# A change to a kernel

A Trainium2 kernel in raw Bass. Each change is traced through the code before it is run; then its result is given, and at the end why.

## The inputs

From the reference program:

~~~python
D_MODEL = 2048
BATCH = 1
SEQ = 512
DEPTH = 2
N_MIXERS = 4
MIX_WIDTH = D_MODEL
GROUP_WIDTH = MIX_WIDTH // N_MIXERS
HEAD_DIM = 128
N_HEADS = GROUP_WIDTH // HEAD_DIM
GLA_DK = HEAD_DIM // 2
GLA_DV = HEAD_DIM
GLA_RANK = 16
GLA_GATE_NORM = 16.0
GLA_CHUNK = 64
SWA_KV_HEADS = N_HEADS // 2
SWA_WINDOW = 128
DIFF_DQK = HEAD_DIM // 2
DIFF_BLOCK = 128
GDN_CONV = 4
GDN_CHUNK = 64
NORM_EPS = 1e-6
PROJ_SIZES = (
    N_HEADS * GLA_DK, N_HEADS * GLA_DK, N_HEADS * GLA_DV, GLA_RANK, GROUP_WIDTH,
    N_HEADS * HEAD_DIM, SWA_KV_HEADS * HEAD_DIM, SWA_KV_HEADS * HEAD_DIM, GROUP_WIDTH,
    N_HEADS * 2 * DIFF_DQK, N_HEADS * 2 * DIFF_DQK, N_HEADS * HEAD_DIM, GROUP_WIDTH,
    3 * GROUP_WIDTH, N_HEADS, N_HEADS, GROUP_WIDTH,
)
PROJ_WIDTH = 7192
kernel_name = "hybrid_parallel_heads_gla_swa_diff_gdn"
_drawn_inputs = setup_inputs
def setup_inputs(seed: int = 0) -> dict:
    key = jax.random.key(seed)
    ks = jax.random.split(key, 20)
    f32 = jnp.float32
    nrm = lambda k, shape: jax.random.normal(k, shape, f32)
    dt = jnp.exp(jax.random.uniform(ks[17], (DEPTH, N_HEADS), f32) * (math.log(0.1) - math.log(0.001)) + math.log(0.001))
    return {
        'x': nrm(ks[0], (BATCH, SEQ, D_MODEL)),
        'norm_g': 1.0 + 0.02 * nrm(ks[1], (DEPTH, D_MODEL)),
        'w_in': nrm(ks[2], (DEPTH, D_MODEL, PROJ_WIDTH)) * D_MODEL ** -0.5,
        'w_out': nrm(ks[3], (DEPTH, MIX_WIDTH, D_MODEL)) * MIX_WIDTH ** -0.5,
        'gla_w_lr2': nrm(ks[4], (DEPTH, GLA_RANK, N_HEADS * GLA_DK)) * GLA_RANK ** -0.5,
        'gla_b_lr2': 0.1 * nrm(ks[5], (DEPTH, N_HEADS * GLA_DK)),
        'gla_norm_g': 1.0 + 0.02 * nrm(ks[6], (DEPTH, GLA_DV)),
        'swa_q_norm_g': 1.0 + 0.02 * nrm(ks[7], (DEPTH, HEAD_DIM)),
        'swa_k_norm_g': 1.0 + 0.02 * nrm(ks[8], (DEPTH, HEAD_DIM)),
        'swa_sinks': nrm(ks[9], (DEPTH, N_HEADS)),
        'diff_q_norm_g': 1.0 + 0.02 * nrm(ks[10], (DEPTH, DIFF_DQK)),
        'diff_k_norm_g': 1.0 + 0.02 * nrm(ks[11], (DEPTH, DIFF_DQK)),
        'diff_lambda': 0.1 * nrm(ks[12], (DEPTH, 4, DIFF_DQK)),
        'diff_subln_g': 1.0 + 0.02 * nrm(ks[13], (DEPTH, HEAD_DIM)),
        'gdn_conv_w': nrm(ks[14], (DEPTH, GDN_CONV, 3 * GROUP_WIDTH)) * GDN_CONV ** -0.5,
        'gdn_A_log': jnp.log(jax.random.uniform(ks[15], (DEPTH, N_HEADS), f32, 1.0, 16.0)),
        'gdn_dt_bias': dt + jnp.log(-jnp.expm1(-dt)),
        'gdn_norm_g': 1.0 + 0.02 * nrm(ks[16], (DEPTH, HEAD_DIM)),
    }
def setup_inputs(seed=0):
    import zlib
    import numpy as np
    out = dict(_drawn_inputs(seed))
    spreads = {}
    factors = {'gla_b_lr2': 3.2,
     'gla_norm_g': 6.782,
     'swa_q_norm_g': 8.0,
     'swa_k_norm_g': 8.0,
     'diff_q_norm_g': 8.0,
     'diff_k_norm_g': 8.0,
     'diff_lambda': 4.35,
     'diff_subln_g': 8.0,
     'gdn_norm_g': 7.168,
     'swa_sinks': 64.0}
    for name, (base, spread) in spreads.items():
        noise = np.random.default_rng([zlib.crc32(name.encode()), seed]).standard_normal(out[name].shape)
        drawn = base * np.exp(spread * noise) if base else spread * noise
        out[name] = __import__('jax').numpy.asarray(drawn.astype(out[name].dtype))
    for name, factor in factors.items():
        out[name] = (out[name] * factor).astype(out[name].dtype)
    return out
~~~

## The kernel

This version passes the check below. Parts that the changes do not touch are left out, as marked.

~~~python
import math
from contextlib import ExitStack
import concourse.bass as bass
import numpy as np
from concourse import mybir
F32 = mybir.dt.float32
F32R = mybir.dt.float32r
U8 = mybir.dt.uint8
ALU = mybir.AluOpType
ACT = mybir.ActivationFunctionType
AX = mybir.AxisListType
P = 128
DEPTH, SEQ, D_MODEL = 2, 512, 2048
TILES = SEQ // P
KT = D_MODEL // P
GW = 512
HEADS, HD, DK = 4, 128, 64
CH = 64
RANK = 16
# ... lines 20 to 36 left out
SM = 32
SMALL_ROWS = P - 8
SLOT = dict(dq=4, dk=5, dv=8, dz=3, bz=4, az=5, aq=6, av=7, bq=11, bkv=9, cq=3, ck=11, cv=12, cz=5)
# ... lines 40 to 42 left out
GDN_STAGES = dict(dz=4, bz=10, az=10, aq=9, av=9)
CONV = dict(dq=10, dk=11, dv=12)
XSLOT = 6
X_PIECES = [range(0, 1), range(1, 2), range(2, 4), range(4, 6), range(6, 8), range(8, 12), range(12, 16)]
EARLY_X = 5
PC = dict(norm=0, y=16, gq_b=32, gk_b=33, gq_c=34, gk_c=35, conv=36)
# ... lines 49 to 56 stand in the diff
        self.sem, self.steps, self.before = sem, steps, before
        self.place = {s: i + 1 for i, s in enumerate(steps)}
        assert len(self.place) == len(steps)
        self.given = 0
    def at(self, layer, step):
        return layer * len(self.steps) + (self.before + self.place[step])
    def before_layer(self, layer):
        return layer * len(self.steps) + self.before
    def one(self, step):
        assert self.steps[self.given % len(self.steps)] == step, (self.steps[self.given % len(self.steps)], step)
        self.given += 1
        return 1
# ... lines 69 to 74 left out
H = range(HEADS)
# ... lines 76 to 98 left out
def gdn_dve():
    y = "y0 y1 y2 y3".split()
    out = ["0.kn", "1.kn"] + [f"{t}.dx{h}" for t in (0, 1) for h in H]
    for u in TWOS:
# ... lines 103 to 116 left out
        out += [f"{b}.{x}" for x in "rn0 rn1 rn2 rn qs".split()] + [f"{a}.redo", f"{a}.mo"] + ([f"{a+2}.kn"] if u + 1 < len(TWOS) else []) + [f"{b}.w"]
        out += [f"{a}.{x}" for x in y] + ([f"{b}.s{x}" for x in ("0", "1", "2", "")] if b < TILES - 1 else [])
        out += [f"{b}.o"] + ([f"{b+2}.dx{h}" for h in H] + [f"{b+2}.kn"] if u + 1 < len(TWOS) else [])
    return out + [f"{TILES-1}.{x}" for x in ["redo", "mo"] + y]
QUADS = range(P // BLK)
# ... lines 122 to 142 stand in the diff
    out = []
    for t in T:
        out += ([f"{t-1}.pv"] if t else []) + [f"{t}.{x}" for x in "s0 s1 pt0 pt1".split()]
# ... lines 146 to 167 left out
def dif_act():
    out = []
    for t in reversed(T):
        old = [f"{t+1}.lno", f"{t+1}.ro"] if t < TILES - 1 else []
# ... lines 172 to 178 left out
def dif_dve():
    out = []
    for t in reversed(T):
        redo, y = ([f"{t+1}.redo"], [f"{t+1}.y{h}" for h in H]) if t < TILES - 1 else ([], [])
# ... lines 183 to 193 left out
def hybrid_trunk(nc, x, wstream, wsmall, pcol, prow, wlr, cf, masks, out, rows, hops):
    ctx = ExitStack()
    with ctx:
        def sb(name, shape, dt=F32):
            return ctx.enter_context(nc.sbuf_tensor(name, shape, dt))
        def sem(name):
            return ctx.enter_context(nc.semaphore(name))
        slots = sb("slots", [P, SLOTS, TILES, GW])
        actT_hi = sb("actT_hi", [P, KT, SEQ], F32R)
        actT_lo = sb("actT_lo", [P, KT, SEQ], F32R)
        w_raw = sb("w_raw", [P, RAW, 2, GW])
# ... lines 205 to 211 stand in the diff
        mask_sb = sb("mask_sb", [P, masks.shape[1] + P], U8)
        pcol_all = sb("pcol_all", [P, DEPTH, NPC])
        prow_all = sb("prow_all", [P, DEPTH, 12])
        neg_lam = sb("neg_lam", [P, DEPTH])
        wlr_sb = sb("wlr_sb", [P, HEADS * DK])
        smT = sb("smT", [P, SEQ])
# ... lines 218 to 226 left out
        def slot(n):
            return slots[:, n - FIRST_SLOT]
# ... lines 229 to 232 left out
        def pcv(l, i):
            return pcol_all[:, l, i:i + 1]
        def unit(n, k):
# ... lines 236 to 251 stand in the diff
            return ap.unsqueeze(2).broadcast_to([parts, ap.shape[1], n])
        acc = [ctx.enter_context(nc.psum_tensor(f"acc{i}", [P, GW], F32)) for i in range(4)]
        banks = ctx.enter_context(nc.psum_tensor("mix", [P, 4, GW], F32))
        mix = [banks[:, i] for i in range(4)]
        mh = [m.rearrange("p (h c) -> p h c", h=HEADS) for m in mix]
# ... lines 257 to 263 left out
        X2_by_r = slot(13)[:, 2].rearrange("p (n r c) -> p r n c", n=4, r=2)
# ... lines 265 to 273 left out
        end_pt = mix[1][:, 256:512].rearrange("p (h c) -> p h c", h=HEADS)
        gs = [dict(ss=general[:, 0, 64 * i:64 * i + 8], lnk=general[:, 0, 64 * i + 8:64 * i + 12],
                   rk=general[:, 0, 64 * i + 12:64 * i + 16], irk=general[:, 0, 64 * i + 16:64 * i + 20],
                   nb=general[:, 0, 64 * i + 20:64 * i + 24], cq=general[:, 0, 64 * i + 24:64 * i + 28],
                   redo=general[:, 0, 64 * i + 28:64 * i + 32], mo=general[:, 0, 64 * i + 32:64 * i + 36])
# ... lines 279 to 290 stand in the diff
                 SB=s7[:, 0:1024].rearrange("p (h c) -> p h c", h=HEADS),
                 PT=s7[:, 1024:2048].rearrange("p (h c) -> p h c", h=HEADS))
        turned_piece = dict(k0=smT[:, 0:256], k1=smT[:, 256:512])
        RQ = general[:, 0].rearrange("p (g c) -> p g c", c=DK)
# ... lines 295 to 314 left out
        wlr_in, masks_in = sem("wlr_in"), sem("masks_in")
# ... lines 316 to 343 left out
        X_ACT = Steps(sem("x_act"), ["hi0", "hi1", "sq0", "sq1"] + [f"{s}{k}" for k in range(2, KT) for s in ("hi", "sq")])
# ... lines 345 to 353 left out
        S_ACT = Steps(sem("setup_act"), ["lnr", "rrow", "half", "eb", "aab", "ea", "la", "A", "L", "LT", "decs"] +
                      [f"yhi{k}" for k in range(3 * HEADS)] + ["yhiA", "yhiB"])
        S_DVE = Steps(sem("setup_dve"), ["smT", "xr", "turned", "ba", "b1", "beta", "nbeta", "av", "sp",
# ... lines 357 to 365 left out
        D_DVE = Steps(sem("gdn_dve"), gdn_dve())
        A_PE = Steps(sem("gla_pe"), gla_pe())
        A_ACT = Steps(sem("gla_act"), gla_act())
        A_DVE = Steps(sem("gla_dve"), ["zero_s", "zero_a", "upto"] + gla_dve())
# ... lines 370 to 373 left out
        Q_ACT = Steps(sem("scaled_act"), [f"q{t}" for t in T])
# ... lines 375 to 462 left out
        def _(pe):
# ... lines 464 to 467 left out
            def plain():
                pe.sem_inc(pe_passed, 1)
# ... lines 470 to 521 left out
            def gdn(l):
# ... lines 523 to 535 left out
                def act_at(step):
                    pe.wait_ge(D_ACT.sem, D_ACT.at(l, step))
# ... lines 538 to 541 left out
                for u in TWOS:
# ... lines 543 to 607 left out
                    yield
                    dve_at(f"{b}.w")
                    if b < TILES - 1:
                        products(b, 1, U["KE"][1], U["W"], "s")
# ... lines 612 to 633 stand in the diff
                        b, p = slice(DK * (h % 2), DK * (h % 2) + DK), h // 2
                        for j in range(2):
                            r = slice(CH * j, CH * j + CH)
# ... lines 637 to 643 stand in the diff
                for p in range(2):
                    for j in range(2):
                        for i in range(2):
                            r, c = slice(CH * j, CH * j + CH), slice(P * p + CH * j, P * p + CH * j + CH)
                            b, h = slice(DK * i, DK * i + DK), 2 * p + i
                            last = nc.tensor.matmul(mh[3 - i][r, h, r], V["QKT"][t % 2][b, 256 + c.start:256 + c.stop],
                                                    V["QKT"][t % 2][b, c], start=True, stop=True)
                last.then_inc(A_PE.sem, A_PE.one(f"{t}.a"))
                for h in H:
# ... lines 653 to 670 stand in the diff
                kv = slot(SLOT["bkv"])
                def values(t):
                    n = min(t, 1) + 1
# ... lines 674 to 686 left out
                else:
                    yield
                    pe.wait_ge(A_DVE.sem, A_DVE.at(l, f"{TILES-1}.y3"))
                yield
                if t == 0:
                    pe.wait_ge(G_ACT.sem, G_ACT.at(l, f"gq{HEADS-1}"))
# ... lines 693 to 703 stand in the diff
                yield
                yield
                for i in range(2):
# ... lines 707 to 714 left out
            def dif(l, t):
# ... lines 716 to 719 left out
                def long_scores(g):
# ... lines 721 to 724 left out
                    else:
                        pe.wait_ge(B_DVE.sem, B_DVE.at(l, f"{TILES-1}.y3"))
# ... lines 727 to 800 left out
                pe.wait_ge(X_DVE.sem, X_DVE.at(l, "g3"))
# ... lines 802 to 808 left out
            for l in range(DEPTH):
# ... lines 810 to 824 left out
                def decay_ready(k, l=l):
                    if k == 8:
                        pe.wait_ge(S_DVE.sem, S_DVE.at(l, "gA"))
                        gl = glog[:, :, :].rearrange("p t h -> p (t h)")
# ... lines 829 to 862 left out
        def _(act):
# ... lines 864 to 930 left out
            for l in range(DEPTH):
                act.dma_start(wlr_sb[:, :], wlr[l:l + 1].rearrange("a r n -> (a r) n")).then_inc(wlr_in, 16)
                x_scale(l)
                def conv_gate(c):
# ... lines 935 to 937 left out
                    for b in range(4):
                        act.wait_ge(acc_free, acc_free_after(l, q, b))
                        nc.scalar.activation(slot(CONV[c])[:, b], slot(SLOT[c])[:, b], ACT.Copy,
                                             scale=pcv(l, PC["conv"] + 4 * (4 * q + b) + 3)) \
# ... lines 942 to 954 left out
                    .then_inc(S_ACT.sem, S_ACT.one("half"))
                nc.scalar.activation(beta[:, :, :], small[:, :, 0:HEADS], ACT.Exp, scale=-1.0) \
                    .then_inc(S_ACT.sem, S_ACT.one("eb"))
                act.wait_ge(S_DVE.sem, S_DVE.at(l, "av"))
# ... lines 959 to 968 left out
                act.wait_ge(S_ACT.sem, S_ACT.at(l, "half"))
# ... lines 970 to 989 left out
                def gdn():
                    w = lambda st, step: act.wait_ge(st.sem, st.at(l, step))
                    s = lambda step: (D_ACT.sem, D_ACT.one(step))
                    def natural(t):
                        G = gs[t % 2]
# ... lines 995 to 1007 left out
                    for u in TWOS:
# ... lines 1009 to 1024 left out
                        for i in range(GAP):
                            yield
                            if u == 0 and i < TILES:
                                if i == 0:
                                    act.wait_ge(acc_free, acc_free_after(l, CHUNKS.index("dz"), 3))
                                nc.scalar.activation(slot(SLOT["bz"])[:, i], slot(SLOT["dz"])[:, i], ACT.Tanh) \
                                    .then_inc(*s(f"{i}.gate"))
                        w(D_DVE, f"u{u}.sum{SUBST[-1]}")
                        by_r = Y_blk.rearrange("p (n r) c -> p r n c", r=2)
                        for i in range(P // BLK):
                            for r in range(2):
                                to = CH * r + BLK * (i % 2)
# ... lines 1037 to 1061 left out
                        nc.scalar.activation(U["W"], U["QS"][0], ACT.Square).then_inc(*s(f"{a}.sqo"))
# ... lines 1063 to 1067 left out
                        nc.scalar.activation(U["W"], U["QS"][1], ACT.Square).then_inc(*s(f"{b}.sqo"))
                        yield
                delta = gdn()
                for c, n in GDN_STAGES.items():
                    for _ in range(n - 1):
                        next(delta)
                    if c == "bz":
                        act.wait_ge(D_DVE.sem, D_DVE.at(l, f"{TILES-1}.g3"))
                    if c == "aq":
                        act.wait_ge(D_DVE.sem, D_DVE.at(l, f"{TILES-1}.qk"))
# ... lines 1078 to 1084 left out
                out_scale(TILES - 1)
                def swa_inverse(c, r, width=HD):
                    act.wait_ge(G_DVE.sem, G_DVE.at(l, f"red{c}"))
                    nc.scalar.activation(r, r, ACT.Ln, bias=eps_t[:, :], scale=1.0 / width) \
# ... lines 1089 to 1107 stand in the diff
                    for m in ([t - 1] if t else []) + ([t] if t == TILES - 1 else []):
                        if m < t:
                            act.wait_ge(A_DVE.sem, A_DVE.at(l, f"{t}.at1"))
                        else:
                            act.wait_ge(A_PE.sem, A_PE.at(l, f"{m}.o"))
# ... lines 1113 to 1118 stand in the diff
                        act.wait_ge(A_ACT.sem, A_ACT.at(l, f"{m}.lno"))
                        nc.scalar.activation(sa, sa, ACT.Exp, scale=-0.5).then_inc(A_ACT.sem, A_ACT.one(f"{m}.ro"))
                    if CHUNKS[8 + t] == "bkv":
                        swa_inverse("q", rsb_q)
# ... lines 1123 to 1140 left out
                    if CHUNKS[8 + t] == "ck":
                        act.wait_ge(G_DVE.sem, G_DVE.at(l, "tc"))
                        act.dma_start(hops[l, 0], slot(SLOT["av"])).then_inc(hop_q_out, 16)
                    if CHUNKS[8 + t] == "bkv":
                        act.wait_ge(acc_free, acc_free_after(l, CHUNKS.index("bkv"), 3))
                        act.wait_ge(A_DVE.sem, A_DVE.at(l, f"{t}.ki"))
# ... lines 1147 to 1149 left out
                def y_hi(k):
                    act.wait_ge(kt_done, kt_value(l, IN_KTS - KT + k))
# ... lines 1152 to 1160 left out
                def squares(t):
                    s = lambda step: (N_ACT.sem, N_ACT.one(f"{t}.{step}"))
# ... lines 1163 to 1175 left out
                def hop_back(t):
                    act.wait_ge(hop_out, 32 * (TILES * l + t + 1))
                    for i, c in enumerate(("cq", "ck")):
                        for r in range(P // BLK):
                            to = (ws[:, :], slot(SLOT[c])[:, t])[i]
# ... lines 1181 to 1183 left out
                def scaled_q(t):
                    act.wait_ge(hop_q, 64 * (TILES * l + t + 1))
                    nc.scalar.activation(slot(SLOT["cq"])[:, t].rearrange("p (h b c) -> p h b c", h=HEADS, c=BLK),
                                         ws[:, :].rearrange("p (b h c) -> p h b c", h=HEADS, c=BLK), ACT.Copy,
                                         scale=pcv(l, PC["gq_c"])).then_inc(Q_ACT.sem, Q_ACT.one(f"q{t}"))
                act.wait_ge(acc_free, acc_free_after(l, CHUNKS.index("ck"), 3))
                act.wait_ge(A_DVE.sem, A_DVE.at(l, f"{TILES-1}.y3"))
# ... lines 1191 to 1250 left out
                for t in back:
# ... lines 1252 to 1276 left out
                    if t == 0:
# ... lines 1278 to 1280 left out
                        nc.scalar.activation(actT_hi[:, 3 * HEADS:KT, P:SEQ], Z["YT"], ACT.Copy,
                                             scale=pcv(l, PC["y"] + 3 * HEADS)) \
# ... lines 1283 to 1307 left out
        def _(dve):
            def plain():
                dve.sem_inc(dve_passed, 1)
# ... lines 1311 to 1363 left out
            def gate(St, l, t, Zs, tmp):
# ... lines 1365 to 1386 left out
            for l in range(DEPTH):
# ... lines 1388 to 1404 left out
                dve.tensor_tensor(smT[0:SMALL_ROWS, :], mix[0][0:SMALL_ROWS, :], rrow[0:SMALL_ROWS, :], ALU.mult).then_inc(*si("smT"))
# ... lines 1406 to 1460 left out
                dve.wait_ge(S_ACT.sem, S_ACT.at(l, "eb"))
# ... lines 1462 to 1466 left out
                av = small[:, :, HEADS:]
# ... lines 1468 to 1498 left out
                def gdn_mean(t):
                    G = gs[t % 2]
# ... lines 1501 to 1512 left out
                def sums_of(t):
                    G, x = gs[t % 2], t % 2
# ... lines 1515 to 1520 left out
                def q_sums(t):
                    G = gs[t % 2]
# ... lines 1523 to 1527 left out
                def gates_of(t):
                    G, x = gs[t % 2], t % 2
# ... lines 1530 to 1532 left out
                def gram(t):
                    G, x = gs[t % 2], t % 2
# ... lines 1535 to 1548 left out
                def old_state(t):
# ... lines 1550 to 1552 left out
                    for h in H:
                        dve.scalar_tensor_tensor(R[:, h], mh[2][:, h], decs[:, 0, t, h:h + 1], R[:, h],
                                                 ALU.mult, ALU.subtract).then_inc(*gi(f"{t}.{('rn0', 'rn1', 'rn2', 'rn')[h]}"))
                    gw(D_PE, f"{t}.qs")
                    dve.tensor_tensor(U["QS"][t % 2], mh[3], cols(decs[:, 0, t]), ALU.mult).then_inc(*gi(f"{t}.qs"))
                def new_values(t):
                    gw(D_PE, f"{t}.tr")
                    dve.tensor_tensor(U["W"], mh[0], cols(gs[t % 2]["nb"]), ALU.mult).then_inc(*gi(f"{t}.w"))
                def new_state(t):
                    gw(D_PE, f"{t}.s")
                    if t:
                        for h in H:
                            dve.scalar_tensor_tensor(U["S"][:, h], U["S"][:, h], decs[:, 2, t, h:h + 1], mh[1][:, h],
                                                     ALU.mult, ALU.add).then_inc(*gi(f"{t}.{('s0', 's1', 's2', 's')[h]}"))
                    else:
                        dve.tensor_copy(U["S"], mh[1]).then_inc(*gi(f"{t}.s"))
                def outputs(t):
                    gw(D_PE, f"{t}.o")
                    if t:
                        gw(D_DVE, f"{t}.qs")
                        dve.tensor_tensor(U["QS"][t % 2], mh[0], U["QS"][t % 2], ALU.add).then_inc(*gi(f"{t}.o"))
                    else:
                        dve.tensor_copy(U["QS"][0], mh[0]).then_inc(*gi(f"{t}.o"))
                def block_inverse(u):
# ... lines 1577 to 1583 left out
                    for i in SUBST:
# ... lines 1585 to 1589 left out
                        dve.tensor_tensor(part_blk[:, :, 0:n], row_blk[:, :, 0:n],
                                          N_blk[:, :, i:i + 1].broadcast_to([P, 8, n]), ALU.mult) \
                            .then_inc(*gi(f"u{u}.part{i}"))
# ... lines 1593 to 1601 left out
                for u in TWOS:
# ... lines 1603 to 1621 left out
                    else:
                        for t in T:
                            gate(D_DVE, l, t, slot(SLOT["dz"])[:, t], slot(SLOT["bz"])[:, t])
                    if u:
                        gw(D_DVE, f"{a-1}.y3")
# ... lines 1627 to 1633 stand in the diff
                    for i in (1, 3):
                        dve.transpose(two_tt[BLK * (i - 1):BLK * i, :, BLK * i:BLK * i + BLK],
                                      X2_cols[BLK * i:BLK * i + BLK, :, 0:BLK]).then_inc(*gi(f"u{u}.tb{i}"))
                    turned_tile("dv", b, U["R"][1], "vn")
# ... lines 1638 to 1662 left out
                dve.wait_ge(D_DVE.sem, D_DVE.at(l, f"{TILES-1}.y3"))
                dve.memset(V["S"][:, 0], 0.0).then_inc(A_DVE.sem, A_DVE.one("zero_s"))
                dve.memset(V["AT"], 0.0).then_inc(A_DVE.sem, A_DVE.one("zero_a"))
                dve.tensor_copy(V["UPTO"], upto).then_inc(A_DVE.sem, A_DVE.one("upto"))
# ... lines 1667 to 1695 left out
                def dif_queries():
                    dve.wait_ge(G_ACT.sem, G_ACT.at(l, "rc"))
                    q = slot(SLOT["cq"]).rearrange("p t (g c) -> p (t g) c", c=DK)
                    dve.tensor_tensor(q, q, cols(rsc_q, n=DK), ALU.mult).then_inc(G_DVE.sem, G_DVE.one("nc"))
# ... lines 1700 to 1705 left out
                def turn_bz(t, rows):
                    dve.wait_ge(B_DVE.sem, B_DVE.at(l, f"{t}.y3"))
# ... lines 1708 to 1724 left out
                def output_sums(t):
                    dve.wait_ge(A_ACT.sem, A_ACT.at(l, f"{t}.sqo1"))
                    dve.reduce_sum(ss[:, 0:4], V["SQO"], AX.X).then_inc(A_DVE.sem, A_DVE.one(f"{t}.redo"))
                def outputs(t):
                    gz = slot(SLOT["az"])[:, t].rearrange("p (h c) -> p h c", h=HEADS)
                    dve.wait_ge(A_ACT.sem, A_ACT.at(l, f"{t}.ro"))
                    dve.wait_ge(A_DVE.sem, A_DVE.at(l, f"{t}.g3"))
# ... lines 1732 to 1748 stand in the diff
                    dve.scalar_tensor_tensor(V["QD"], V["EB"], DK ** -0.5, q, ALU.mult, ALU.mult).then_inc(*s("qd"))
                    dve.tensor_tensor(V["KI"], V["ENB"], k, ALU.mult).then_inc(*s("ki"))
                    w(A_DVE, "ki")
                    both = s13[:, 0:512].rearrange("p (n c) -> p n c", n=4)
                    turned = V["QKT"][t % 2].rearrange("p (n c) -> p n c", n=4)
                    for r in QUADS:
                        for c in QUADS:
                            rows, cs = slice(BLK * r, BLK * r + BLK), slice(BLK * c, BLK * c + BLK)
                            dve.transpose(turned[cs, :, rows], both[rows, :, cs]).then_inc(*s(f"qk{r}{c}"))
                    grown = V["EB"].rearrange("p (q c) -> p q c", q=2)
                    for j in range(2):
                        for c in QUADS:
                            rows, cs = slice(CH * j + BLK, CH * j + CH), slice(BLK * c, BLK * c + BLK)
                            dve.transpose(V["EBT"][cs, j], grown[rows, :, cs]).then_inc(*s(f"d{j}{c}"))
                    w(A_PE, "a")
                    for i in range(2):
                        plain()
                        dve.copy_predicated(V["AT"][:, i::2], heads(m_upto)[:, 0:2], mh[3 - i][:, i::2]) \
# ... lines 1767 to 1784 stand in the diff
                        output_sums(t)
                        outputs(t)
                    if t == 0:
# ... lines 1788 to 1807 left out
                def sums(t):
                    s = lambda step: (N_DVE.sem, N_DVE.one(f"{t}.{step}"))
                    dve.wait_ge(N_ACT.sem, N_ACT.at(l, f"{t}.ck"))
                    dve.reduce_sum(ss[:, 0:8], RQ, AX.X).then_inc(*s("redc"))
                def normalise(t):
                    s = lambda step: (N_DVE.sem, N_DVE.one(f"{t}.{step}"))
                    dve.wait_ge(N_ACT.sem, N_ACT.at(l, f"{t}.rc"))
                    v = slot(SLOT["ck"])[:, t].rearrange("p (g c) -> p g c", c=DK)
                    dve.tensor_tensor(v, v, cols(rs[:, 0:8], n=DK), ALU.mult).then_inc(*s("ck"))
# ... lines 1817 to 1829 left out
                for t in T:
                    w = lambda st, s, t=t: dve.wait_ge(st.sem, st.at(l, f"{t}.{s}"))
                    s = lambda step, t=t: (B_DVE.sem, B_DVE.one(f"{t}.{step}"))
# ... lines 1833 to 1836 left out
                    for h in H:
                        w(B_PE, f"s{h//2}")
                        dve.scalar_tensor_tensor(W["SB"][:, h, 0:n], win[:, 256 - n:256], -SLOPES_B[h],
                                                 mix[2 + h // 2][:, 256 * (h % 2):256 * (h % 2) + n],
                                                 ALU.mult, ALU.add).then_inc(*s(f"b{h}"))
# ... lines 1842 to 1846 left out
                    dve.reduce_max(sa, W["SB"][:, :, 0:P], AX.X).then_inc(*s("mx"))
# ... lines 1848 to 1852 left out
                    dve.tensor_tensor(sd, sb2, prow_all[:, l, PR["sink"]:PR["sink"] + 4], ALU.add).then_inc(*s("es"))
# ... lines 1854 to 1898 left out
                def add(q, n, last_kt):
# ... lines 1900 to 1918 left out
                for t in back:
# ... lines 1920 to 1973 left out
                    def long_weights(h):
# ... lines 1975 to 1983 left out
                        dve.scalar_tensor_tensor(S[0], S[1], stat[:, 24 + h:25 + h], S[0],
                                                 ALU.mult, ALU.add).then_inc(*s(f"w{h}"))
# ... lines 1986 to 2011 left out
                    dve.tensor_tensor(Z["OS"], mh[3], cols(stat[:, 16:24:2]), ALU.mult).then_inc(*s("os"))
# ... lines 2013 to 2028 left out
                        x_second_part(l + 1)
                if l + 1 < DEPTH:
                    x_third_part(l + 1)
# ... lines 2032 to 2053 stand in the diff
    a = {k: np.asarray(v) for k, v in inputs.items()}
    L = DEPTH
    win = a["w_in"].reshape(L, KT, P, -1)
    parts = [win[..., OFF[c]:OFF[c] + GW] for c in CHUNKS]
    wo = a["w_out"].reshape(L, 4, HEADS, P, D_MODEL)[:, OUT_GROUPS].reshape(L, KT, P, D_MODEL)
# ... lines 2059 to 2095 left out
    args = [nc.dram_tensor(k, v.shape, mybir.dt.from_np(v.dtype), kind="ExternalInput").ap()
            for k, v in arrays.items()]
    args.append(nc.dram_tensor("out_x", (D_MODEL, SEQ), F32, kind="ExternalOutput").ap())
    args.append(nc.dram_tensor("rows", (DEPTH, TILES * HEADS, P), F32, kind="Internal").ap())
    args.append(nc.dram_tensor("hops", (DEPTH, 2, P, TILES, GW), F32, kind="Internal").ap())
# ... lines 2101 to 2103 left out
~~~

## The check

Each version is built for the chip and then run in the instruction-level simulator with its race detector on. The run must end, and the outputs must be finite and agree with the reference within bounds. A version can fail by a data race, a semaphore race, a deadlock, NaN or inf, wrong values, a read of memory that it has not written, or a refusal by the build. The simulator fills memory that was never written with NaN and refuses most reads of bytes that still belong to an earlier tile.

## Change 1, to the kernel above

~~~diff
--- before.py
+++ after.py
@@ -49,8 +49,8 @@
 NPC = 36 + 12 * 4
 PR = dict(sink=0, alog=4, dtb=8, lam=12, linit=12 + 4 * DK, one_less=13 + 4 * DK)
 NPR = 14 + 4 * DK
-LEVELS = 6
 BLK = 32
+SEEN = P + BLK
 GAP = 9
 class Steps:
     def __init__(self, sem, steps, before=0):
@@ -122,21 +122,27 @@
 def gla_pe():
     out = []
     for t in T:
-        out += [f"{t}.u", f"{t}.cum"] + ([f"{t-1}.o"] if t else []) + [f"{t}.a", f"{t}.us"]
+        out += ["p0.u", "p0.cum"] if t == 0 else ["p1.cum"] if t == 2 else []
+        out += ([f"{t-1}.o"] if t else []) + [f"{t}.a", f"{t}.us"] + (["p1.u"] if t == 1 else [])
     return out + [f"{TILES-1}.o"]
 def gla_act():
     out = []
     for t in T:
-        out += [f"{t}.{x}" for x in "abs e l eb enb gate".split()]
-        out += [f"{m}.{x}" for m in ([t - 1] if t else []) + ([t] if t == TILES - 1 else []) for x in "sqo0 sqo1 lno ro".split()]
+        out += [f"p0.{x}" for x in "abs e l".split()] if t == 0 else []
+        out += [f"{t}.{x}" for x in "eb enb gate".split()]
+        for m in ([t - 1] if t else []) + ([t] if t == TILES - 1 else []):
+            out += [f"{m}.sqo0", f"{m}.sqo1"] + ([f"p1.{x}" for x in "abs e l".split()] if t == 1 else []) + [f"{m}.lno", f"{m}.ro"]
     return out
 def gla_dve():
     out = []
     for t in T:
-        out += [f"{t}.{x}" for x in "g gh gl qd ki".split() + [f"qk{r}{c}" for r in QUADS for c in QUADS]]
+        out += [f"p0.{x}" for x in "g gh gl".split()] if t == 0 else []
+        out += [f"{t}.{x}" for x in ["qd", "ki"] + [f"qk{r}{c}" for r in QUADS for c in QUADS]]
         out += [f"{t}.d{j}{c}" for j in range(2) for c in QUADS] + [f"{t}.at0", f"{t}.at1"]
-        out += ([f"{t-1}.redo"] + [f"{t-1}.y{h}" for h in H] if t else [])
         out += [f"{t}.{x}" for x in ("u0 s00 s01 u1 s10 s11" if t < TILES - 1 else "u0 s00 s01").split()]
+        out += [f"{t-1}.redo"] if t else []
+        out += [f"p1.{x}" for x in "g gh gl".split()] if t == 1 else []
+        out += [f"{t-1}.y{h}" for h in H] if t else []
         out += [f"{t}.g3"]
     return out + [f"{TILES-1}.{x}" for x in "redo y0 y1 y2 y3".split()]
 def swa_pe():
@@ -205,7 +211,7 @@
         w_hi = sb("w_hi", [P, HI, 2, GW], F32R)
         w_lo = sb("w_lo", [P, RING, GW], F32R)
         ws = sb("ws", [P, KT * SM])
-        halves = sb("halves", [P, 768], F32R)
+        halves = sb("halves", [P, 2 * GW + P], F32R)
         zeros = sb("zeros", [P, 1])
         general = sb("general", [P, 2, GW])
         cf_sb = sb("cf_sb", [P, cf.shape[1]])
@@ -236,16 +242,14 @@
             return slot(n)[:, k].rearrange("p (h c) -> p h c", h=HEADS)
         gen = [general[:, i].rearrange("p (h c) -> p h c", h=HEADS) for i in range(2)]
         ident = cf_sb[:, 0:128]
-        upto, after, upto_all, after_all = (cf_sb[:, 128 * i:128 * i + 128] for i in range(1, 5))
-        win = cf_sb[:, 640:896]
-        dist = cf_sb[:, 896:1792]
-        ones = cf_sb[:, 1792:1920]
-        half = cf_sb[:, 1920:1922]
-        pick = cf_sb[0:SMALL_ROWS, 1922:1930]
-        diag_blk = cf_sb[:, 1930:1930 + BLK]
-        after_blk = cf_sb[:, 1930 + BLK:1930 + 2 * BLK]
-        m_x = [mask_sb[:, 128 * i:128 * i + 128] for i in range(LEVELS)]
-        m_upto = mask_sb[:, 128 * LEVELS:128 * LEVELS + 128]
+        upto, upto_all, after_all = (cf_sb[:, 128 * i:128 * i + 128] for i in range(1, 4))
+        win = cf_sb[:, 512:768]
+        dist = cf_sb[:, 768:1664]
+        ones = cf_sb[:, 1664:1792]
+        diag_blk = cf_sb[:, 1792:1792 + BLK]
+        after_blk = cf_sb[:, 1792 + BLK:1792 + 2 * BLK]
+        m_lower = mask_sb[:, 0:128]
+        m_upto = mask_sb[:, 128:256]
         def heads(ap):
             return ap.unsqueeze(1).broadcast_to([P, HEADS, 128])
         def cols(ap, n=128, parts=P):
@@ -279,12 +283,14 @@
               for i in range(2)]
         s12 = slot(12).rearrange("p a b -> p (a b)")
         s13 = slot(13).rearrange("p a b -> p (a b)")
-        V = dict(T0=s12[:, 128:384], G=s12[:, 384:640], EB=s12[:, 640:896],
+        V = dict(G=s12[:, 128:640], EB=s12[:, 640:896],
                  ENB=s13[:, 512:768], EBT=s12[:, 0:128].rearrange("p (j q c) -> p j q c", j=2, q=2),
                  QD=s13[:, 0:256], KI=s13[:, 256:512],
-                 GH=halves[:, 0:256], GL=halves[:, 256:512], UPTO=halves[:, 512:640],
+                 GH=halves[:, 0:GW], GL=halves[:, GW:2 * GW], UPTO=halves[:, 2 * GW:],
                  QKT=(s12[:, 1536:2048], s12[:, 1024:1536]), GATE=unit(13, 3), SQO=gen[1], AT=gen[0],
                  S=s13[:, 768:1536].rearrange("p (s p2 c) -> p s p2 c", s=3, p2=2))
+        added = mix[0].rearrange("p (j p2 c) -> p j p2 c", j=2, p2=2)
+        two_gates = mix[1]
         s6 = slot(6).rearrange("p a b -> p (a b)")
         s7 = slot(7).rearrange("p a b -> p (a b)")
         W = dict(QT=slot(QT_SLOT), KT=s6[:, 0:1024].rearrange("p (g n) -> p g n", g=2), GATE=unit(6, 3),
@@ -612,22 +618,24 @@
                     products(b, 0, U["QK"][1], U["W"], "o")
                     yield
             def gla(l, t):
-                yield
-                if t:
-                    pe.wait_ge(A_DVE.sem, A_DVE.at(l, f"{t-1}.u1"))
-                else:
-                    pe.wait_ge(D_DVE.sem, D_DVE.at(l, f"{TILES-1}.y3"))
-                pe.wait_ge(wlr_in, l * 16 + 16)
-                nc.tensor.matmul(mix[1][:, 0:256], smT[:, t * P:t * P + P], wlr_sb[:, :],
-                                 start=True, stop=True).then_inc(A_PE.sem, A_PE.one(f"{t}.u"))
-                yield
-                pe.wait_ge(A_DVE.sem, A_DVE.at(l, f"{t}.gl"))
-                for part in ("GH", "GL"):
-                    last = nc.tensor.matmul(mix[0][:, 0:256], V["UPTO"], V[part],
-                                            start=(part == "GH"), stop=(part == "GL"))
-                last.then_inc(A_PE.sem, A_PE.one(f"{t}.cum"))
-                yield
-                yield
+                def gate_products(u):
+                    pe.wait_ge(wlr_in, l * 16 + 16)
+                    for m in (2 * u, 2 * u + 1):
+                        last = nc.tensor.matmul(two_gates[:, 256 * (m % 2):256 * (m % 2) + 256], smT[:, m * P:m * P + P],
+                                                wlr_sb[:, :], start=True, stop=True)
+                    last.then_inc(A_PE.sem, A_PE.one(f"p{u}.u"))
+                def sums_in_chunks(u):
+                    pe.wait_ge(A_DVE.sem, A_DVE.at(l, f"p{u}.gl"))
+                    for part in ("GH", "GL"):
+                        last = nc.tensor.matmul(two_gates, V["UPTO"], V[part], start=(part == "GH"), stop=(part == "GL"))
+                    last.then_inc(A_PE.sem, A_PE.one(f"p{u}.cum"))
+                def with_values(t):
+                    pe.wait_ge(A_DVE.sem, A_DVE.at(l, f"{t}.at1"))
+                    if t:
+                        pe.wait_ge(A_DVE.sem, A_DVE.at(l, f"{t-1}.y3"))
+                    for h in H:
+                        nc.tensor.matmul(mh[3 - h % 2][:, h ^ 1], V["AT"][:, h],
+                                         slot(SLOT["av"])[:, t, HD * h:HD * h + HD], start=h < 2, stop=False)
                 def from_state(t):
                     pe.wait_ge(A_DVE.sem, A_DVE.at(l, f"{t}.s11" if t < TILES - 1 else f"{t}.s01"))
                     for h in H:
@@ -637,7 +645,18 @@
                             last = nc.tensor.matmul(mh[3 - h % 2][r, h ^ 1], V["QKT"][t % 2][b, P * p + CH * j:P * p + CH * j + CH],
                                                     V["S"][b, (2 * t + j) % 3, p], start=False, stop=h > 1)
                     last.then_inc(A_PE.sem, A_PE.one(f"{t}.o"))
+                yield
+                if t == 0:
+                    pe.wait_ge(D_DVE.sem, D_DVE.at(l, f"{TILES-1}.y3"))
+                    gate_products(0)
+                yield
+                if t == 0:
+                    sums_in_chunks(0)
+                    yield
+                yield
                 pe.wait_ge(A_DVE.sem, A_DVE.at(l, f"{t}.qk33"))
+                if t in (1, 3):
+                    with_values(t - 1)
                 plain()
                 if t:
                     from_state(t - 1)
@@ -653,18 +672,20 @@
                     for j in range(2 if t < TILES - 1 else 1):
                         r = slice(CH * j, CH * j + CH)
                         o = slice(DK * (h % 2), DK * (h % 2) + DK)
-                        last = nc.tensor.matmul(mh[j][o, h // 2], V["KI"][r, DK * h:DK * h + DK],
+                        last = nc.tensor.matmul(added[o, j, h // 2], V["KI"][r, DK * h:DK * h + DK],
                                                 slot(SLOT["av"])[r, t, HD * h:HD * h + HD], start=True, stop=True)
                 last.then_inc(A_PE.sem, A_PE.one(f"{t}.us"))
+                if t == 1:
+                    gate_products(1)
+                if t:
+                    yield
                 yield
                 yield
-                pe.wait_ge(A_DVE.sem, A_DVE.at(l, f"{t}.at1"))
-                if t:
-                    pe.wait_ge(A_DVE.sem, A_DVE.at(l, f"{t-1}.y3"))
-                for h in H:
-                    nc.tensor.matmul(mh[3 - h % 2][:, h ^ 1], V["AT"][:, h],
-                                     slot(SLOT["av"])[:, t, HD * h:HD * h + HD], start=h < 2, stop=False)
-                if t == TILES - 1:
+                if t == 1:
+                    with_values(t)
+                    sums_in_chunks(1)
+                elif t == TILES - 1:
+                    with_values(t)
                     from_state(t)
                 yield
             def swa(l, t):
@@ -693,11 +714,19 @@
                     pe.wait_ge(G_DVE.sem, G_DVE.at(l, "tk"))
                 else:
                     pe.wait_ge(B_DVE.sem, B_DVE.at(l, f"{t-1}.y3"))
-                n = min(t, 1) + 1
+                if t:
+                    plain()
                 for h in H:
-                    last = nc.tensor.matmul(mix[2 + h // 2][:, 256 * (h % 2):256 * (h % 2) + P * n], W["QT"][:, h, P * t:P * t + P],
-                                            W["KT"][:, h // 2, P * (t + 1 - n):P * (t + 1)],
-                                            start=True, stop=True)
+                    to = 256 * (h % 2)
+                    if t:
+                        for r in range(P // BLK):
+                            q0, k0 = P * t + BLK * r, P * (t - 1) + BLK * r
+                            last = nc.tensor.matmul(
+                                mix[2 + h // 2][BLK * r:BLK * r + BLK, to + BLK * r:to + BLK * r + SEEN],
+                                W["QT"][:, h, q0:q0 + BLK], W["KT"][:, h // 2, k0:k0 + SEEN], start=True, stop=True)
+                    else:
+                        last = nc.tensor.matmul(mix[2 + h // 2][:, to:to + P], W["QT"][:, h, 0:P],
+                                                W["KT"][:, h // 2, 0:P], start=True, stop=True)
                     if h % 2:
                         last.then_inc(B_PE.sem, B_PE.one(f"{t}.s{h//2}"))
                 yield
@@ -1089,19 +1118,28 @@
                         .then_inc(G_ACT.sem, G_ACT.one(f"ln{c}"))
                     act.wait_ge(G_ACT.sem, G_ACT.at(l, f"ln{c}"))
                     nc.scalar.activation(r, r, ACT.Exp, scale=-0.5).then_inc(G_ACT.sem, G_ACT.one(f"r{c}"))
+                def soft_plus(u):
+                    s = lambda step: (A_ACT.sem, A_ACT.one(f"p{u}.{step}"))
+                    act.wait_ge(A_PE.sem, A_PE.at(l, f"p{u}.u"))
+                    nc.scalar.activation(V["G"], two_gates, ACT.Abs).then_inc(*s("abs"))
+                    act.wait_ge(A_ACT.sem, A_ACT.at(l, f"p{u}.abs"))
+                    nc.scalar.activation(V["G"], V["G"], ACT.Exp, scale=-1.0).then_inc(*s("e"))
+                    act.wait_ge(A_ACT.sem, A_ACT.at(l, f"p{u}.e"))
+                    nc.scalar.activation(V["G"], V["G"], ACT.Ln, bias=1.0).then_inc(*s("l"))
+                soft_plus(0)
                 for t in T:
                     w = lambda st, s, t=t: act.wait_ge(st.sem, st.at(l, f"{t}.{s}"))
                     s = lambda step, t=t: (A_ACT.sem, A_ACT.one(f"{t}.{step}"))
-                    w(A_PE, "u")
-                    nc.scalar.activation(V["T0"], mix[1][:, 0:256], ACT.Abs).then_inc(*s("abs"))
-                    w(A_ACT, "abs")
-                    nc.scalar.activation(V["T0"], V["T0"], ACT.Exp, scale=-1.0).then_inc(*s("e"))
-                    w(A_ACT, "e")
-                    nc.scalar.activation(V["T0"], V["T0"], ACT.Ln, bias=1.0).then_inc(*s("l"))
-                    w(A_PE, "cum")
-                    nc.scalar.activation(V["EB"], mix[0][:, 0:256], ACT.Exp, scale=1.0 / 16).then_inc(*s("eb"))
-                    nc.scalar.activation(V["ENB"], mix[0][:, 0:256], ACT.Exp, scale=-1.0 / 16).then_inc(*s("enb"))
+                    if t % 2 == 0:
+                        act.wait_ge(A_PE.sem, A_PE.at(l, f"p{t // 2}.cum"))
+                    if t:
+                        act.wait_ge(A_DVE.sem, A_DVE.at(l, f"{t-1}.d1{P//BLK-1}"))
+                    summed = two_gates[:, 256 * (t % 2):256 * (t % 2) + 256]
+                    nc.scalar.activation(V["EB"], summed, ACT.Exp, scale=1.0 / 16).then_inc(*s("eb"))
+                    nc.scalar.activation(V["ENB"], summed, ACT.Exp, scale=-1.0 / 16).then_inc(*s("enb"))
                     gz = slot(SLOT["az"])[:, t].rearrange("p (h c) -> p h c", h=HEADS)
+                    if t:
+                        act.wait_ge(A_DVE.sem, A_DVE.at(l, f"{t-1}.g3"))
                     nc.scalar.activation(V["GATE"], gz, ACT.Tanh).then_inc(*s("gate"))
                     if t == TILES - 1:
                         swa_inverse("c", rsc_q, DK)
@@ -1113,6 +1151,8 @@
                         for i in range(2):
                             nc.scalar.activation(V["SQO"][:, i::2], mh[3 - i][:, 1 - i::2], ACT.Square) \
                                 .then_inc(A_ACT.sem, A_ACT.one(f"{m}.sqo{i}"))
+                        if t == 1:
+                            soft_plus(1)
                         act.wait_ge(A_DVE.sem, A_DVE.at(l, f"{m}.redo"))
                         nc.scalar.activation(sa, ss[:, 0:4], ACT.Ln, bias=eps_t[:, :], scale=1.0 / HD) \
                             .then_inc(A_ACT.sem, A_ACT.one(f"{m}.lno"))
@@ -1627,7 +1667,7 @@
                     turned_tile("dq", a, U["QN"][a], "qn")
                     gw(D_PE, f"u{u}.q")
                     plain()
-                    dve.copy_predicated(X2_by_r, m_x[LEVELS - 1][:, 0:CH].unsqueeze(1).unsqueeze(1)
+                    dve.copy_predicated(X2_by_r, m_lower[:, 0:CH].unsqueeze(1).unsqueeze(1)
                                         .broadcast_to([P, 2, 4, CH]),
                                         p_out.rearrange("p r (n c) -> p r n c", n=4)).then_inc(*gi(f"u{u}.x"))
                     gw(D_DVE, f"u{u}.x")
@@ -1732,17 +1772,19 @@
                     for h in H:
                         dve.scalar_tensor_tensor(gz[:, h], mh[3 - h % 2][:, h ^ 1], sa[:, h:h + 1], gz[:, h],
                                                  ALU.mult, ALU.mult).then_inc(A_DVE.sem, A_DVE.one(f"{t}.y{h}"))
+                def log_gates(u):
+                    s = lambda step: (A_DVE.sem, A_DVE.one(f"p{u}.{step}"))
+                    dve.wait_ge(A_ACT.sem, A_ACT.at(l, f"p{u}.l"))
+                    dve.scalar_tensor_tensor(V["G"], two_gates, 0.0, V["G"], ALU.min, ALU.subtract).then_inc(*s("g"))
+                    dve.wait_ge(A_DVE.sem, A_DVE.at(l, f"p{u}.g"))
+                    dve.tensor_copy(V["GH"], V["G"]).then_inc(*s("gh"))
+                    dve.wait_ge(A_DVE.sem, A_DVE.at(l, f"p{u}.gh"))
+                    dve.tensor_tensor(V["GL"], V["G"], V["GH"].bitcast(F32), ALU.subtract).then_inc(*s("gl"))
+                log_gates(0)
                 for t in T:
                     w = lambda st, s, t=t: dve.wait_ge(st.sem, st.at(l, f"{t}.{s}"))
                     s = lambda step, t=t: (A_DVE.sem, A_DVE.one(f"{t}.{step}"))
                     q, k = slot(SLOT["aq"])[:, t, 0:256], slot(SLOT["aq"])[:, t, 256:512]
-                    w(A_ACT, "l")
-                    dve.scalar_tensor_tensor(V["G"], mix[1][:, 0:256], 0.0, V["T0"], ALU.min, ALU.subtract) \
-                        .then_inc(*s("g"))
-                    w(A_DVE, "g")
-                    dve.tensor_copy(V["GH"], V["G"]).then_inc(*s("gh"))
-                    w(A_DVE, "gh")
-                    dve.tensor_tensor(V["GL"], V["G"], V["GH"].bitcast(F32), ALU.subtract).then_inc(*s("gl"))
                     w(A_ACT, "enb")
                     if t == 0:
                         dve.wait_ge(acc_free, acc_free_after(l, CHUNKS.index("av"), 3))
@@ -1767,18 +1809,21 @@
                             .then_inc(*s(f"at{i}"))
                     w(A_PE, "us")
                     w(A_DVE, "at1")
-                    if t:
-                        output_sums(t - 1)
-                        outputs(t - 1)
                     for j in range(2 if t < TILES - 1 else 1):
                         old, new = V["S"][:, (2 * t + j) % 3], V["S"][:, (2 * t + j + 1) % 3]
                         if j:
                             w(A_DVE, "s01")
-                        dve.tensor_tensor(new, mh[j][:, 0:2], old, ALU.add).then_inc(*s(f"u{j}"))
+                        dve.tensor_tensor(new, added[:, j], old, ALU.add).then_inc(*s(f"u{j}"))
                         w(A_DVE, f"u{j}")
                         for p in range(2):
                             dve.tensor_scalar(new[:, p], new[:, p], V["EBT"][:, j, p, BLK - 1:BLK], None,
                                               ALU.mult).then_inc(*s(f"s{j}{p}"))
+                    if t:
+                        output_sums(t - 1)
+                    if t == 1:
+                        log_gates(1)
+                    if t:
+                        outputs(t - 1)
                     gz = slot(SLOT["az"])[:, t].rearrange("p (h c) -> p h c", h=HEADS)
                     gate(A_DVE, l, t, gz, V["GATE"])
                     if t == TILES - 1:
@@ -2032,22 +2077,16 @@
 def constants():
     s, c = np.arange(P)[:, None], np.arange(P)[None, :]
     same = (s // CH) == (c // CH)
-    f = [s == c, same & (s <= c), same & (s > c), s <= c, s > c]
+    f = [s == c, same & (s <= c), s <= c, s > c]
     f = [a.astype(np.float32) for a in f]
     d = s + P - np.arange(2 * P)[None, :]
     f.append(np.where((d >= 0) & (d < P), d, BIG).astype(np.float32))
     d = s + 3 * P - np.arange(7 * P)[None, :]
     f.append(np.where(d >= 0, d, BIG).astype(np.float32))
     f.append(np.ones((P, P), np.float32))
-    f.append((s // CH == c[:, 0:2]).astype(np.float32))
-    f.append((s % SM == RANK + c[:, 0:2 * HEADS]).astype(np.float32))
     f += [(s % BLK == c[:, 0:BLK]).astype(np.float32), (s % BLK < c[:, 0:BLK]).astype(np.float32)]
-    u = []
     r, e = s % CH, c % CH
-    for lv in range(LEVELS):
-        b = 2 ** lv
-        u.append(((r // (2 * b)) == (e // (2 * b))) & ((r // b) % 2 == 1) & ((e // b) % 2 == 0))
-    return np.concatenate(f, 1), np.concatenate(u, 1).astype(np.float32)
+    return np.concatenate(f, 1), ((r >= BLK) & (e < BLK)).astype(np.float32)
 def kernel(**inputs):
     import concourse.bacc as bacc
     from concourse.bass_utils import run_bass_kernel_spmd
~~~

### Trace

1. Hunks in order.
- Constants: `LEVELS` goes, `SEEN = 160` comes.
- `gla_pe`, `gla_act`, `gla_dve`: the gate steps become pair steps `p0.*`, `p1.*`.
- `halves`: 768 to 1152 columns, F32R.
- `cf_sb` and `mask_sb` views: new offsets; `after`, `half`, `pick`, `m_x` go; `m_lower` comes.
- `V`: `G` is 512 wide, `GH`/`GL` 512, `T0` gone; `added` lies in `mix[0]`, `two_gates` is `mix[1]`.
- PE `gla`: pair gate products, `with_values` moved, state sums go to `added`.
- PE `swa`: four 32-row score matmuls per head for t > 0, and `plain()`.
- ACT: `soft_plus(u)`, new waits on `d13` and `g3`.
- DVE: mask operand, `log_gates(u)`, state sums read `added`, outputs moved later.
- `constants()`: fewer columns.

2. Constants. New `f` is ident 0:128, upto 128:256, `s <= c` 256:384, `s > c` 384:512, win 512:768, dist 768:1664, ones 1664:1792, then 32 + 32 columns from 1792. Every view agrees. The mask `(r >= BLK) & (e < BLK)` equals the old level 5 (b = 32, r // 64 = e // 64 = 0). Hidden uses of the deleted names or of the mask load are not printed and carry no weight.

3. Space. `halves` adds 384 × 4 = 1536 B, `cf_sb` loses 138 × 4 = 552 B, `mask_sb` loses 640 B: +344 B per partition. The total cannot be formed from printed sizes. In slot 12, EBT 0:128, G 128:640, EB 640:896 and QKT 1024:2048 do not overlap.

4. Step order on PE. Emitted: p0.u, p0.cum, 0.a, 0.us; at t=1 0.o, 1.a, 1.us, p1.u, then p1.cum; t=2 1.o, 2.a, 2.us; t=3 2.o, 3.a, 3.us, 3.o. The list gives the same order. Yields per t: t=0 gives 1+1+1+1+2+1 = 7; t>0 gives 1+1+1+1+2+1 = 7; the old count is 7. ACT at t=1 emits eb, enb, gate, 0.sqo0, 0.sqo1, p1.abs, e, l, 0.lno, 0.ro, as listed. DVE at t=1 emits u and s steps, 0.redo, p1.g, gh, gl, 0.y0-3, 1.g3, as listed.

5. Can the new waits form a cycle? PE t=1 waits `1.qk33`; DVE needs `1.enb`; ACT needs `0.d13` and the already finished p0.cum. PE then gives 1.a, 1.us and p1.u with no further wait on ACT. ACT passes `1.at1`, squares, and does `soft_plus(1)` on p1.u. DVE passes 0.redo, p1.gl and, after 0.ro, 0.y3. PE `with_values(1)` waits `0.y3`, and `sums_in_chunks(1)` waits p1.gl. ACT at t=2 waits p1.cum. Before `2.gate` it waits `1.g3`, which needs only `1.gate` and earlier work. No cycle.

6. Is `mix[1]` overwritten too soon? p1.u follows PE's wait on `1.qk33`, which follows DVE's wait on `1.enb`, the last reader of the p0 sums. p1.cum follows `p1.gl`, whose DVE predecessors read `two_gates`, and ACT's abs precedes p1.l. GH/GL for pair 1 are written after p0.cum was consumed. Closed.

7. Is `AT` overwritten before `with_values` reads it? `with_values(0)` precedes 1.a, `with_values(1)` precedes 2.a and `with_values(2)` precedes 3.a on PE; DVE writes AT(t) only after `w(A_PE, "a")`. The S slots written at t=1 are 0 and 1, and `from_state(0)` reads 0 and 1; it precedes 1.a and 1.us, for which DVE waits. QKT[0] is rewritten at t=2; DVE then has passed 0.y3, hence 0.o. All closed.

8. Accumulation at t=2: `with_values(1)` starts banks 2 and 3, and `sums_in_chunks(1)` touches only bank 1. `from_state(1)` adds with `start=False` before 2.a clears bits. The later `start=True` in 2.a clears bits and not data, and its columns h differ from the output columns h^1. Closed.

9. Scores in `swa`. For r=3, columns to+96 to to+256 and keys P(t-1)+96 to P(t+1), both in range. Query s sees window columns s+1 to s+128, so block r needs 32r+1 to 32r+159, inside 32r to 32r+160. DVE still reads all 256 columns, and the rest hold older bank contents. `win` is BIG there, which masks any finite old value. The four matmuls use all 128 contraction rows and differ in column tile; the Trainium skill's PSUM page lets different column tiles access one bank, in disjoint partitions, at the same time. Closed.

10. State sums. New line: `nc.tensor.matmul(added[o, j, h // 2], V["KI"][r, ...], slot(SLOT["av"])[r, ...], start=True, stop=True)` with `r = slice(CH * j, CH * j + CH)`. Addresses: h=0, j=0 uses array rows 0-63 and writes partitions 0-63, columns 0:128 of `mix[0]`. The next matmul, h=0, j=1, uses rows 64-127 and writes partitions 0-63, columns 256:384 of the same `mix[0]`. Next are h=1, j=0 (partitions 64-127, columns 0:128) and h=1, j=1 (columns 256:384). No wait stands between them. Data columns are disjoint and every product has `start=True, stop=True`, so values and has_written bits are harmless. Does queue order suffice?

11. The operands' start partition picks the row tile, so j=0 and j=1 are different row tiles. The Trainium skill's PSUM page says different row tiles cannot access one bank at the same time, that software must separate them, and that two such writes into one bank × quadrant raise the collision error at four or more fp32 columns. Its TensorE page has matmuls on different row groups running concurrently, starts about 4 ns apart; in-order completion does not keep them apart. Here the width is 128 columns, and quadrants 0 and 1 are shared by h=0's pair.

12. Does the old form avoid this? It wrote `mh[j]`: row tile 0 to bank 0, row tile 1 to bank 1. The `.a` matmuls read rows `b = DK * i` and write `mh[3 - i]`; `from_state` reads rows by h % 2 and writes `mh[3 - h % 2]`. Each row tile has its own bank throughout, at the cost of split copies and split squares. The changed line alone breaks that rule. The suspicion is not closed: at t = 0, 1, 2 each h has the pair; t = 3 has j=0 only.

13. DVE's side of `added`: `u0` and `u1` follow `w(A_PE, "us")`, and the next us follows `qk33` of the next tile. That part is ordered.

14. Weighing. Counts, cycles, window coverage and buffer reuse all close. The one open fault is the unordered pair of row-tile writes into `mix[0]`, first met at 0.us in layer 0 and independent of how the other engines are timed. The remaining doubt is whether the detector treats row tiles on one queue as concurrent. The forecast is a PSUM bank conflict at the state sums.

Verdict before the run: it fails with a data race (chance of passing: 30 in 100).

### Result

The version failed with a data race.

~~~text
PsumBankConflict: PSUM bank conflict (core 0): PE WRITE(mix) and the earlier PE WRITE(mix) both use PSUM bank 4, partitions 0-31, and nothing orders them: the earlier instruction is PE instruction #1873 and engine PE is only synchronized with PE instructions through #1822. PSUM collision: two Tensor Engine matmuls from different row tiles (stationary operands at SBUF partitions 0 and 64, tiling mode 64x64) write the same PSUM bank quadrant (partitions 0-63 and 0-63) without ordering. The PE array runs different row tiles of one tiling mode concurrently; on trn2 this is NRT error 1004 (PSUM_COLLISION) at 4 or more fp32 columns per matmul and silently wrong sums at 1-2 columns.
Prior Instruction I-5056 :  PE Matmult out=[dt.float32@mix_set:[[2048, 64], [1, 128]]] in=[dt.float32@slots_set+8192:[[22528, 64], [1, 128]], dt.float32@slots_set+20736:[[22528, 64], [1, 64]]] start_tensor_calc=True stop_tensor_calc=True tile_size=(64, 64) tile_position=(0, 0) 
Current Instruction I-5057 :  PE Matmult out=[dt.float32@mix_set+256:[[2048, 64], [1, 128]]] in=[dt.float32@slots_set+1449984:[[22528, 64], [1, 128]], dt.float32@slots_set+1462528:[[22528, 64], [1, 64]]] start_tensor_calc=True stop_tensor_calc=True tile_size=(64, 64) tile_position=(64, 0) 
~~~

## Trying a fix

Steps 10 and 11 found it: I-5056 and I-5057 are the h=0 pair of `{t}.us` products, tile positions (0, 0) and (64, 0), both into `mix[0]`. `mix[1]` holds live gate sums, so the repair orders the two row tiles by a completion wait.

~~~diff
--- before.py
+++ after.py
@@ -124,5 +124,6 @@
     for t in T:
         out += ["p0.u", "p0.cum"] if t == 0 else ["p1.cum"] if t == 2 else []
-        out += ([f"{t-1}.o"] if t else []) + [f"{t}.a", f"{t}.us"] + (["p1.u"] if t == 1 else [])
+        out += ([f"{t-1}.o"] if t else []) + [f"{t}.a"] + ([f"{t}.us0"] if t < TILES - 1 else [])
+        out += [f"{t}.us"] + (["p1.u"] if t == 1 else [])
     return out + [f"{TILES-1}.o"]
 def gla_act():
@@ -669,6 +670,9 @@
                                                     V["QKT"][t % 2][b, c], start=True, stop=True)
                 last.then_inc(A_PE.sem, A_PE.one(f"{t}.a"))
-                for h in H:
-                    for j in range(2 if t < TILES - 1 else 1):
+                for j in range(2 if t < TILES - 1 else 1):
+                    if j:
+                        last.then_inc(A_PE.sem, A_PE.one(f"{t}.us0"))
+                        pe.wait_ge(A_PE.sem, A_PE.at(l, f"{t}.us0"))
+                    for h in H:
                         r = slice(CH * j, CH * j + CH)
                         o = slice(DK * (h % 2), DK * (h % 2) + DK)
~~~

All four j=0 products finish before any j=1 product starts, so no two row tiles meet in `mix[0]`; across tiles, `us` and the next `qk33` order them. The new step `us0` stands in the list where the code emits it, and PE waits only on its own issued work, so no cycle arises. No space is added. The remaining risk is a second fault hidden behind the first, most likely in the narrowed scores. Chance of passing: 77 in 100.

The patched version passed the check.

The pass confirms that the completion wait orders the two row tiles in `mix[0]` for the simulator; the patched version was not run on a chip. It cures the fault. It gives up the overlap of the j=0 products with the j=1 products, and keeps both `added` and `two_gates`. "`mix[1]` holds live gate sums" is true at t=0 and t=2; at t=1 the `p0` sums are spent before `1.us`, and `p1.u` comes after it.

## Why change 1 failed

The deciding rule is in the Trainium skill's PSUM page: two TensorE writes from different row tiles may not be in one bank and quadrant at the same time, and software must keep them apart. Before the change `mh[j]` gave each row tile its own bank. A chip would be harmed: each matmul has 128 fp32 columns, and that page measured error 1004 for such writes at 4 or more. This kernel was not run on a chip.

The trace in hindsight. Steps 10 and 11 decided it, and step 12 named what had protected the original. The result settles the doubt in step 14: the checker does treat row tiles on the PE queue as concurrent. Step 9's claim that `win` masks any finite old value rests on the unprinted values of `BIG` and `SLOPES_B`, and step 2 sets hidden uses of deleted names aside. The patched version keeps those edits and passes, which supports both steps for the simulator only. Step 3 formed no space total; the build reached simulation.

To carry over. When a change moves the outputs of matmuls from different row tiles of one tiling mode into one PSUM bank, check whether the outputs share a quadrant and whether a completion wait separates the matmuls; disjoint columns and one PE queue do not protect them.
